# A change to a kernel

A Trainium2 kernel in Tile. Each change is traced through the code before it is run; then its result is given, and at the end why.

## The inputs

From the reference program:

~~~python
D_MODEL = 1024
BATCH = 1
SEQ = 2048
DEPTH = 1
HEAD_DIM = 64
D_MIX = D_MODEL
D_ATTN = D_MIX // 2
D_SGU = D_MIX - D_ATTN
N_ATTN_HEADS = D_ATTN // HEAD_DIM
N_SGU_GROUPS = D_SGU // HEAD_DIM
SGU_GROUP_DIM = D_SGU // N_SGU_GROUPS
D_IN_PROJ = 3 * D_ATTN + 2 * D_SGU
DILATED_BRANCHES = ((128, 1), (512, 4), (2048, 16))
SGU_CHUNK = 128
D_FF = 4 * D_MODEL
N_REL_BUCKETS = 32
REL_MAX_DISTANCE = 1024
RMS_EPS = 1e-6
LN_EPS = 1e-5
NEG_INF = -1e30
kernel_name = "hymba_dilated_attn_gmlp_sandwich"
_drawn_inputs = setup_inputs
def setup_inputs(seed: int = 0) -> dict:
    key = jax.random.key(seed)
    ks = jax.random.split(key, 16)
    f32 = jnp.float32
    def nrm(k, shape, scale):
        return jax.random.normal(k, shape, f32) * scale
    def gain(k, shape):
        return 1.0 + 0.05 * jax.random.normal(k, shape, f32)
    return {
        "x": jax.random.normal(ks[0], (BATCH, SEQ, D_MODEL), f32),
        "g_pre_mix": gain(ks[1], (DEPTH, D_MODEL)),
        "w_in": nrm(ks[2], (DEPTH, D_MODEL, D_IN_PROJ), D_MODEL ** -0.5),
        "sgu_ln_g": gain(ks[3], (DEPTH, D_SGU)),
        "sgu_ln_b": nrm(ks[4], (DEPTH, D_SGU), 0.02),
        "sgu_w": nrm(ks[5], (DEPTH, N_SGU_GROUPS, SGU_CHUNK, SGU_CHUNK), SGU_CHUNK ** -0.5),
        "sgu_b": gain(ks[6], (DEPTH, N_SGU_GROUPS, SGU_CHUNK)),
        "w_out": nrm(ks[7], (DEPTH, D_MIX, D_MODEL), D_MIX ** -0.5),
        "g_post_mix": gain(ks[8], (DEPTH, D_MODEL)),
        "g_pre_ffn": gain(ks[9], (DEPTH, D_MODEL)),
        "w_ff1": nrm(ks[10], (DEPTH, D_MODEL, D_FF), D_MODEL ** -0.5),
        "w_ff2": nrm(ks[11], (DEPTH, D_FF, D_MODEL), D_FF ** -0.5),
        "g_post_ffn": gain(ks[12], (DEPTH, D_MODEL)),
        "rel_bias": nrm(ks[13], (N_REL_BUCKETS, N_ATTN_HEADS), 0.5),
    }
def setup_inputs(seed=0):
    import zlib
    import numpy as np
    out = dict(_drawn_inputs(seed))
    spreads = {}
    factors = {'sgu_ln_b': 5.746}
    for name, (base, spread) in spreads.items():
        noise = np.random.default_rng([zlib.crc32(name.encode()), seed]).standard_normal(out[name].shape)
        drawn = base * np.exp(spread * noise) if base else spread * noise
        out[name] = __import__('jax').numpy.asarray(drawn.astype(out[name].dtype))
    for name, factor in factors.items():
        out[name] = (out[name] * factor).astype(out[name].dtype)
    return out
~~~

## The kernel

This version passes the check below. Parts that the changes do not touch are left out, as marked.

~~~python
import math
from contextlib import ExitStack
import concourse.bass as bass
import concourse.tile as tile
from concourse import mybir
from concourse.masks import make_identity
from concourse._compat import with_exitstack
F32 = mybir.dt.float32
F32R = mybir.dt.float32r
BF16 = mybir.dt.bfloat16
AF = mybir.ActivationFunctionType
ALU = mybir.AluOpType
PSUM = bass.MemoryType.PSUM
DRAM = bass.MemoryType.DRAM
P = 128
S = 2048
D = 1024
NH = 8
DH = 64
FF = 4096
RMS_EPS = 1e-6
LN_EPS = 1e-5
NEG = -1e30
VPAD = 256
DILS = (1, 4, 16)
class Ctx:
    pass
def in_order(tc, start, names):
    last = {}
    for i in tc.nc.cur_bb.bb.instructions[start:]:
        e = str(i.engine).split(".")[-1]
        if e not in names:
            continue
        if e in last:
            tc.add_manual_dep(i, last[e].name,
                              mybir.DependencyInfo(mybir.DependencyClass.NoSync, mybir.DependencyReason.DATA),
                              reason="order")
        last[e] = i
def f32(ap):
    return ap.bitcast(F32)
def split_sbuf(nc, src, hi, lo, scale=None):
    if scale is not None:
        nc.scalar.activation(hi, src, AF.Copy, scale=scale)
        nc.vector.scalar_tensor_tensor(lo, src, scale, f32(hi), ALU.mult, ALU.subtract)
        return
    nc.scalar.copy(hi, src)
    nc.vector.tensor_tensor(lo, src, f32(hi), ALU.subtract)
def piece(nc, c, src, scale=None):
    raw = c.rp.tile([P, 512], F32, name="wraw", tag=c.rtag, bufs=c.nraw)
    nc.sync.dma_start(raw, src)
    wh = c.wp.tile([P, 512], F32R, name="wh", tag="wh")
    wl = c.wp.tile([P, 512], F32R, name="wl", tag="wl")
    split_sbuf(nc, raw, wh, wl, scale)
    return wh, wl
def split_psum(nc, ps, hi, lo, scale=None):
    if scale is None:
        nc.scalar.copy(hi, ps)
        nc.vector.tensor_tensor(lo, ps, f32(hi), ALU.subtract)
    else:
        nc.scalar.activation(hi, ps, AF.Copy, scale=scale)
        nc.vector.scalar_tensor_tensor(lo, ps, scale, f32(hi), ALU.mult, ALU.subtract)
def mm3(nc, out, lh, ll, rh, rl, start=False, stop=False):
    nc.tensor.matmul(out, lhsT=lh, rhs=rl, start=start, stop=False)
    nc.tensor.matmul(out, lhsT=ll, rhs=rh, start=False, stop=False)
    nc.tensor.matmul(out, lhsT=lh, rhs=rh, start=False, stop=stop)
def rstd_pow(nc, out, ms, eps, c):
    nc.gpsimd.tensor_scalar(out, ms, eps, None, ALU.add)
    nc.gpsimd.tensor_tensor(out, out, c.mhalf[:, 0:1], ALU.pow)
def bcast_row(nc, pool, row, n, name, tag=None):
    t = pool.tile([P, n], F32, name=name, tag=tag or name, bufs=1)
    nc.sync.dma_start(t, row.partition_broadcast(P))
    return t
def bias_tables(tc, c, a, oh, pool, psum):
    nc = tc.nc
    rb = pool.tile([33, NH], F32, name="rb", tag="rb", bufs=1)
    nc.gpsimd.memset(rb, 1.0)
    nc.sync.dma_start(rb[0:32, :], a["rel_bias"])
    for br in range(3):
        sl = slice(br * 384, (br + 1) * 384)
        ohs = pool.tile([33, 384], F32, name="ohs", tag="ohs", bufs=1)
        nc.sync.dma_start(ohs, oh[:, sl])
        tabs = pool.tile([NH, 384], F32, name="tabs", tag="tabs", bufs=1)
        t = psum.tile([P, 512], F32, name="tb", tag="tp")
# ... lines 84 to 88 left out
def fload(nc, c, src):
    raw = c.fk.tile([P, 4, P], F32, name="fr", tag="fr", bufs=3)
    nc.sync.dma_start(raw, src)
    return raw
def fsplit(nc, c, raw):
    hi = c.fk.tile([P, 4, P], F32R, name="xh", tag="xh", bufs=2)
    lo = c.fk.tile([P, 4, P], F32R, name="xl", tag="xl", bufs=2)
    nc.gpsimd.tensor_scalar(hi, raw, 1.0, 0.0, ALU.mult, ALU.add)
    nc.gpsimd.tensor_tensor(lo, raw, f32(hi), ALU.subtract)
    return hi, lo
def qk_tiles(c):
    return [c.qk.tile([P, S], F32R, name=n, tag=n) for n in ("qs", "ks")]
def qk_load(nc, c, h, qs, ks, k):
    e, rows = k // 2, slice((k // 2) * DH, (k // 2) * DH + DH)
    r = slice((h % 2) * DH, (h % 2) * DH + DH)
    if k % 2 == 0:
        nc.sync.dma_start(f32(qs[rows]), f32(c.qd[(e + h) % 2][h // 2][r]))
    else:
        nc.sync.dma_start(f32(ks[rows]), f32(c.kd[0][h // 2][r]))
def stage1(tc, c, a, oh):
    nc = tc.nc
    with ExitStack() as ctx:
        hp = ctx.enter_context(tc.tile_pool(name="s1h", bufs=2))
        wk = ctx.enter_context(tc.tile_pool(name="s1k", bufs=2))
        sm = ctx.enter_context(tc.tile_pool(name="s1s", bufs=4))
        pm = ctx.enter_context(tc.tile_pool(name="s1p", bufs=6, space=PSUM))
        pt = ctx.enter_context(tc.tile_pool(name="s1t", bufs=2, space=PSUM))
        c.rp, c.rtag, c.nraw = wk, "wraw", 6
        zctx = ExitStack()
        zp = zctx.enter_context(tc.tile_pool(name="s1z", bufs=2, side="right"))
        x2 = a["x"][0]
        def new_h():
            hh = hp.tile([P, 8, 512], F32R, name="hh", tag="hh")
            hl = hp.tile([P, 8, 512], F32R, name="hl", tag="hl")
            return hh, hl
        def prep(h, blk, i):
            hh, hl = h
            r0 = blk * 512 + i * P
            xt = wk.tile([P, D], F32, name="xt", tag="xt", bufs=4)
            nc.sync.dma_start(xt, x2[r0:r0 + P, :])
            jk = wk.tile([P, D], BF16, name="jk", tag="jk", bufs=1)
            ms = sm.tile([P, 1], F32, name="ms", tag="ms")
            nc.scalar.activation(jk, xt, AF.Square, scale=1.0 / 32.0, accum_out=ms)
            rs = sm.tile([P, 1], F32, name="rs", tag="rs")
            rstd_pow(nc, rs, ms, RMS_EPS, c)
            if blk < 2:
                nc.vector.tensor_scalar(xt, xt, rs, None, ALU.mult)
            else:
                nc.scalar.activation(xt, xt, AF.Copy, scale=rs)
            ht = wk.tile([P, 8, P], F32, name="ht", tag="ht")
            ts = slice(i * P, (i + 1) * P)
            for j in range(2):
                t = pt.tile([P, 512], F32, name="tp", tag="tp")
                for k in range(4):
                    kc = 4 * j + k
                    nc.tensor.transpose(t[:, k * P:(k + 1) * P], xt[:, kc * P:(kc + 1) * P], c.ident)
                split_psum(nc, t.rearrange("p (k t) -> p k t", k=4), hh[:, 4 * j:4 * j + 4, ts], hl[:, 4 * j:4 * j + 4, ts])
            nc.gpsimd.tensor_tensor(ht, f32(hh[:, :, ts]), f32(hl[:, :, ts]), ALU.add)
            nc.scalar.dma_start(c.hd[4 * blk + i], ht)
        def prep_all(blk):
            h = new_h()
            for i in range(4):
                prep(h, blk, i)
            return h
        win = a["w_in"][0]
        def wpiece(col0, kc):
            return piece(nc, c, win[kc * P:(kc + 1) * P, col0:col0 + 512], scale=c.gmix[:, kc:kc + 1])
        def wload(col0):
            return [wpiece(col0, kc) for kc in range(8)]
        def banks():
            return [pm.tile([P, 512], F32, name=f"mm{i}", tag="mm") for i in range(4)]
        def chan_major(ws, h):
            hh, hl = h
            bs = banks()
            for kc in range(8):
                wh, wl = ws[kc]
                for m in range(4):
                    cs = slice(m * P, (m + 1) * P)
                    mm3(nc, bs[m], wh[:, cs], wl[:, cs], hh[:, kc, :], hl[:, kc, :], kc == 0, kc == 7)
            return bs
        def tok_major(ws, h, by_tile=False):
            hh, hl = h
            bs = banks()
            order = [(kc, m) for kc in range(8) for m in range(4)]
            if by_tile:
                order.sort(key=lambda x: x[1])
            for kc, m in order:
                ts = slice(m * P, (m + 1) * P)
                mm3(nc, bs[m], hh[:, kc, ts], hl[:, kc, ts], *ws[kc], kc == 0, kc == 7)
            return bs
        def do_v(ws, h, blk, by_tile=False):
            for m, b in enumerate(tok_major(ws, h, by_tile)):
                vt = wk.tile([P, NH, 2 * DH], F32R, name="vt", tag="vt", bufs=3)
                bv = b.rearrange("p (h d) -> p h d", h=NH)
                split_psum(nc, bv, vt[:, :, 0:DH], vt[:, :, DH:])
                r0 = blk * 512 + m * P
                nc.sync.dma_start(f32(c.vd[VPAD + r0:VPAD + r0 + P]), f32(vt))
        def do_qk(ws, h, blk, dst, scale):
            for m, b in enumerate(chan_major(ws, h)):
                e2 = wk.tile([P, 2, 512], F32R, name="e2", tag="vt", bufs=3)
# ... lines 189 to 200 left out
        def do_zv(ws, h):
            vh = zp.tile([P, 4, 512], F32R, name="vh", tag="vh")
            vl = zp.tile([P, 4, 512], F32R, name="vl", tag="vl")
            for m, b in enumerate(tok_major(ws, h)):
                z = zp.tile([P, 512], F32, name="z", tag="z")
                nc.scalar.activation(z, b, AF.Gelu_apprx_tanh)
                st = sm.tile([P, nc.vector.BN_STATS_DIM], F32, name="st", tag="st")
                nc.vector.bn_stats(st, z)
                mv = sm.tile([P, nc.vector.BN_AGGR_DIM], F32, name="mv", tag="mv")
                nc.vector.bn_aggr(mv, st)
                rs = sm.tile([P, 1], F32, name="rs2", tag="rs2")
# ... lines 212 to 217 left out
        def do_sgu(v, blk):
            vh, vl = v
            u = zp.tile([P, 4, 512], F32, name="u", tag="u", bufs=1)
            for j in range(4):
                ps = pm.tile([P, 512], F32, name="sg", tag="mm")
# ... lines 223 to 234 left out
        wsh = zp.tile([P, 8, P], F32R, name="wsh", tag="wsh", bufs=1)
        wsl = zp.tile([P, 8, P], F32R, name="wsl", tag="wsl", bufs=1)
        bT = zp.tile([P, 8], F32, name="bT", tag="bT", bufs=1)
        def consts():
            wr = wk.tile([P, 8, P], F32, name="wr", tag="xt", bufs=4)
            nc.sync.dma_start(wr, a["sgu_w"][0].rearrange("g t s -> t g s"))
            for j in range(2):
                t = pt.tile([P, 512], F32, name="tpw", tag="tp")
# ... lines 243 to 246 left out
            br = wk.tile([8, P], F32, name="br", tag="br", bufs=1)
            nc.sync.dma_start(br, a["sgu_b"][0])
            t = pt.tile([P, 512], F32, name="tpb", tag="tp")
            nc.tensor.transpose(t[:, 0:8], br, c.ident[0:8, 0:8])
            nc.vector.tensor_copy(bT, t[:, 0:8])
        def gates(ws, hs, b0, w_next, between=None):
            v = do_zv(ws, hs[0])
            if between:
                between()
            w = wload(w_next)
            v2 = do_zv(ws, hs[1])
            do_sgu(v, b0)
            do_qk(w, hs[0], b0, c.qd, 0.125)
            do_sgu(v2, b0 + 1)
            return w
# ... lines 262 to 275 left out
        zeros = wk.tile([P, NH, 2 * DH], F32, name="zeros", tag="vt", bufs=3)
# ... lines 277 to 297 left out
        c.qk = c.fctx.enter_context(tc.tile_pool(name="s2q", bufs=2, side="right"))
        c.fk = c.fctx.enter_context(tc.tile_pool(name="s2fk", bufs=2, side="right"))
        c.unit = [c.hd[i, :, 4 * hf:4 * hf + 4, :] for i in range(16) for hf in range(2)]
# ... lines 301 to 306 left out
def stage2(tc, c, a):
    nc = tc.nc
    LEAD = 2
    with ExitStack() as ctx:
        cst = ctx.enter_context(tc.tile_pool(name="s2c", bufs=1))
        vp = ctx.enter_context(tc.tile_pool(name="s2v", bufs=2))
        pp = ctx.enter_context(tc.tile_pool(name="s2p", bufs=25))
        tp = ctx.enter_context(tc.tile_pool(name="s2t", bufs=2))
        wk = ctx.enter_context(tc.tile_pool(name="s2k", bufs=2))
        sm = ctx.enter_context(tc.tile_pool(name="s2s", bufs=2))
        ctx.enter_context(c.fctx)
        fk = c.fk
        c.rp, c.rtag, c.nraw = fk, "fr", 3
        ps_s = ctx.enter_context(tc.tile_pool(name="s2ps", bufs=2, space=PSUM))
        ps_t = ctx.enter_context(tc.tile_pool(name="s2pt", bufs=3, space=PSUM))
        ps_o = ctx.enter_context(tc.tile_pool(name="s2po", bufs=1, space=PSUM))
        ps_f = ctx.enter_context(tc.tile_pool(name="s2pf", bufs=2, space=PSUM))
        dr = ctx.enter_context(tc.tile_pool(name="s2d", bufs=2, space=DRAM))
# ... lines 325 to 327 left out
        def loadb(o, br):
            off, n = (127, 256) if br < 2 else (191, 128)
            t = o.b[br] = wk.tile([P, n], F32, name=f"bias{br}", tag=f"bias{br}", bufs=1)
            ap = c.bt[o.h, 0:1, br * 384 + off:br * 384 + off + n]
            nc.sync.dma_start(t, bass.AP(ap.tensor, ap.offset, [[3 * 384, P], [1, n]]))
        def paced(f, *args):
            ins = nc.cur_bb.bb.instructions
            at = len(ins)
            r = f(*args)
            pe = next((i for i in reversed(ins[:at]) if str(i.engine).split(".")[-1] == "PE"), None)
            if pe is not None:
                for i in ins[at:]:
                    if "DMA" in type(i).__name__:
                        tc.add_manual_dep(i, pe.name,
                                          mybir.DependencyInfo(mybir.DependencyClass.Sync, mybir.DependencyReason.DATA),
                                          reason="pace")
            return r
        def load(h):
            o = Head()
            m, r = h // 2, slice((h % 2) * DH, (h % 2) * DH + DH)
            o.h = h
            o.qs, o.ks = (c.qs, c.ks) if h == 0 else qk_tiles(c)
            o.kl = cst.tile([P, S], F32R, name="kl", tag="kl", bufs=2)
            o.nm = sm.tile([P, 3, 16], F32, name="nm", tag="nm")
            o.dn = sm.tile([P, 3, 16], F32, name="dn", tag="dn")
            o.p, o.s, o.t, o.v, o.b, o.qg = {}, {}, {}, {}, {}, {}
            def part(k):
                if k < 4:
                    qk_load(nc, c, h, o.qs, o.ks, k)
                else:
                    for rows in (slice(0, DH), slice(DH, P)):
                        nc.sync.dma_start(f32(o.kl[rows]), f32(c.kd[1][m][r]))
            o.part = part
            return o
        def loadv(o, br):
            vh = c.vd[:, o.h, :]
            v = vp.tile([P, 20, P], F32R, name="v", tag="v")
# ... lines 365 to 367 left out
            elif br == 1:
                v = o.v[br] = v.rearrange("p (r c) d -> p r c d", r=4)
                v4 = vh.rearrange("(l r) d -> l r d", r=4)
                for k in range(5):
                    nc.sync.dma_start(f32(v[:, :, k, :]), f32(v4[P * k:P * k + P]))
            else:
                o.v[br] = v[:, 0:16, :]
                nc.sync.dma_start(f32(v[:, 0:16, :]), f32(vh[VPAD:VPAD + S].rearrange("(p r) d -> p r d", r=16)))
        def regroup(o, g):
            t = o.qg[g] = cst.tile([P, 4, P], F32R, name="qg", tag="qg", bufs=2)
            n = 16 if g < 4 else 4
            q = f32(o.qs).rearrange("p (l r) -> p r l", r=n)
            src = q[:, 4 * g:4 * g + 4, :] if g < 4 else q[:, g - 4, :].rearrange("p (j l) -> p j l", j=4)
            nc.gpsimd.tensor_copy(t, src)
        def queries(o, br, i):
            if br == 0:
                return o.qs[:, i * P:(i + 1) * P]
            return o.qg[4 * (2 - br) + i // 4][:, i % 4, :]
        def keys(t, br, i, lo, hi):
            v = t.rearrange("p (r l) -> p r l", r=4)
            if br == 0:
                return v[:, :, lo // 4:hi // 4]
            if br == 1:
                return v[:, i // 4, lo:hi]
            return v[:, i % 4].rearrange("p (l a) -> p a l", a=4)[:, i // 4, :]
        def col(br, i):
            return i if br != 1 else (i % 4) * 4 + i // 4
        def window(br, i):
            if br == 2:
                return 0, P, 0
            nb = 16 if br == 0 else 4
            j = i % nb
            lo, hi = (64 if j == 0 else 0), (192 if j == nb - 1 else 256)
            return lo, hi, P * j - 64
        def blocks(g, w2):
            br, k = 2 - g // 4, g % 4
            if br < 2:
                return [(br, 4 * k + 2 * w2 + e, 256 * e, 256) for e in range(2)]
            return [(br, 4 * k + e, P * e, P) for e in range(4)]
        def halves(g):
            return 2 if g >= 4 else 1
        def scores(o, g, w2):
            ps = ps_s.tile([P, 512], F32, name="s", tag="s")
            todo = []
            for br, i, at, wd in blocks(g, w2):
                lo, hi, base = window(br, i)
                so = ps[:, at + lo:at + hi]
                out = so.rearrange("p (r l) -> p r l", r=4) if br == 0 else so
                ql = queries(o, br, i)
                nc.tensor.matmul(out, lhsT=ql, rhs=keys(o.kl, br, i, base + lo, base + hi), start=True, stop=False)
                nc.tensor.matmul(out, lhsT=ql, rhs=keys(o.ks, br, i, base + lo, base + hi), start=False, stop=True)
                todo.append((br, i, at, lo, hi, so))
            o.s[g, w2] = todo
        def maxima(o, g, w2):
            p = o.p[g, w2] = pp.tile([P, 512], F32, name="p", tag="p")
            for br, i, at, lo, hi, so in o.s.pop((g, w2)):
                cc = col(br, i)
                if lo:
# ... lines 426 to 429 left out
                if br == 0:
                    so = so.rearrange("p (r l) -> p l r", r=4)
                    po, bo = (x.rearrange("p (l r) -> p l r", r=4) for x in (po, bo))
                nc.vector.tensor_tensor_reduce(po, so, bo, -1.0, 1e38, ALU.add, ALU.min, o.nm[:, br, cc:cc + 1])
        def to_positions(src, y, tag, q=(nc.sync, nc.sync)):
            t = ps_s.tile([P, 512], F32, name="tx", tag="s")
            st = sm.tile([16, P], F32, name="st" + tag, tag="st")
            x2 = dr.tile([S], F32, name="x2" + tag, tag="x2" + tag)
            nc.sync.dma_start(x2.rearrange("(j p r) -> p j r", j=4, r=4),
                              src[:, 1, :].rearrange("p (j r) -> p j r", r=4))
            nc.tensor.transpose(t[0:16, 0:P], src[:, 0, :], c.ident)
            nc.vector.tensor_copy(st, t[0:16, 0:P])
            x1 = dr.tile([S], F32, name="x1" + tag, tag="x1" + tag)
            q[0].dma_start(x1.rearrange("(t p) -> t p", p=P), st)
            q[1].dma_start(y[:, 1, :], x2.rearrange("(p c) -> p c", c=16))
            q[1].dma_start(y[:, 0, :], x1.rearrange("(p c) -> p c", c=16))
        def exchange(o):
            y = sm.tile([P, 2, 16], F32, name="y", tag="y")
            to_positions(o.nm, y, "a")
            yield
            o.m = sm.tile([P, 3, 16], F32, name="m", tag="m")
            mm = o.m[:, 2, :]
            nc.vector.tensor_tensor(mm, y[:, 0, :], y[:, 1, :], ALU.min)
            nc.vector.tensor_tensor(mm, mm, o.nm[:, 2, :], ALU.min)
            zt = sm.tile([16, P], F32, name="zt", tag="zt")
            z = dr.tile([S], F32, name="z", tag="z")
            nc.sync.dma_start(z.rearrange("(p c) -> p c", c=16), mm)
            nc.sync.dma_start(o.m[:, 1, :].rearrange("p (j r) -> p j r", r=4),
                              z.rearrange("(j p r) -> p j r", j=4, r=4))
            nc.sync.dma_start(zt, z.rearrange("(t p) -> t p", p=P))
            yield
            t = ps_s.tile([P, 512], F32, name="tz", tag="s")
            nc.tensor.transpose(t[:, 0:16], zt, c.ident[0:16, 0:16])
            nc.vector.tensor_copy(o.m[:, 0, :], t[:, 0:16])
        def denominators(o):
            y = sm.tile([P, 2, 16], F32, name="yd", tag="yd")
            last = o.h == NH - 1
            to_positions(o.dn, y, "b", (nc.scalar, nc.sync) if last else (nc.sync, nc.sync))
            yield
            d = sm.tile([P, 16], F32, name="d", tag="d")
            nc.vector.tensor_tensor(d, y[:, 0, :], y[:, 1, :], ALU.add)
            nc.vector.tensor_tensor(d, d, o.dn[:, 2, :], ALU.add)
            nc.vector.reciprocal(d, d)
            nc.sync.dma_start(c.rd[o.h].rearrange("(p c) -> p c", c=16), d)
        def exps(o, g, w2):
            p = o.p[g, w2]
            for br, i, at, wd in blocks(g, w2):
                lo, hi, _ = window(br, i)
                cc = col(br, i)
                nc.scalar.activation(p[:, at + lo:at + hi], p[:, at + lo:at + hi], AF.Exp, bias=o.m[:, br, cc:cc + 1],
                                     scale=-1.0, accum_out=o.dn[:, br, cc:cc + 1])
        def transposes(o, g, w2):
            p = o.p.pop((g, w2))
            if w2 == 0:
                n = 512 * halves(g)
                o.t[g] = [tp.tile([P, n], F32R, name=x, tag=x) for x in ("th", "tl")]
            ps = ps_t.tile([P, 512], F32, name="t", tag="t")
            for w in range(4):
                sl = slice(w * P, (w + 1) * P)
                nc.tensor.transpose(ps[:, sl], p[:, sl], c.ident)
            o.s[g, w2, "t"] = ps
        def upper(o, g, w2):
            nc.scalar.copy(o.t[g][0][:, 512 * w2:512 * w2 + 512], o.s[g, w2, "t"])
        def lower(o, g, w2):
            th, tl = (x[:, 512 * w2:512 * w2 + 512] for x in o.t[g])
            nc.vector.tensor_tensor(tl, o.s.pop((g, w2, "t")), f32(th), ALU.subtract)
        def values(o, g):
            br, k = 2 - g // 4, g % 4
            if g == 0:
                o.acc = wk.tile([P, S], F32, name="acc", tag="acc", bufs=1)
            th, tl = o.t.pop(g)
            ops = o.s[g, "o"] = ps_o.tile([P, 512], F32, name="o", tag="o")
            if br < 2:
                v = o.v[br]
                todo = []
                for ch in (1, 3, 2, 0, 4):
                    vc = v[:, 4 * k + ch, :] if br == 0 else v[:, k, ch, :]
                    todo.append((vc, slice(max(0, 256 * ch - P), min(1024, 256 * ch + P)),
                                 slice(max(0, P * (ch - 1)), min(512, P * (ch + 1)))))
            else:
                todo = [(o.v[br][:, 4 * k + w, :], slice(w * P, (w + 1) * P), slice(w * P, (w + 1) * P))
                        for w in range(4)]
            for z, (vc, sl, so) in enumerate(todo):
                nc.tensor.matmul(ops[:, so], lhsT=vc, rhs=tl[:, sl], start=z == 0, stop=False)
                nc.tensor.matmul(ops[:, so], lhsT=vc, rhs=th[:, sl], start=False, stop=z == len(todo) - 1)
        def gather(o, g):
            br, k = 2 - g // 4, g % 4
            ops = o.s.pop((g, "o"))
            if br == 2:
                av = o.acc.rearrange("p (l r) -> p r l", r=16)[:, 4 * k:4 * k + 4, :]
                nc.scalar.copy(av, ops.rearrange("p (r l) -> p r l", r=4))
            elif br == 1:
                av = o.acc.rearrange("p (l r) -> p r l", r=4)[:, k, :]
                nc.vector.tensor_tensor(av, ops, av, ALU.add)
            else:
                sl = slice(512 * k, 512 * k + 512)
                av = o.acc[:, sl] if k < 3 else wk.tile([P, 512], F32, name="av", tag="av", bufs=1)
                nc.vector.tensor_tensor(av, ops, o.acc[:, sl], ALU.add)
                lo = wk.tile([DH, 512], F32, name="lo", tag="lo", bufs=1)
                nc.sync.dma_start(lo, av[DH:P])
                later(2 * step + 3, combine(o, av, lo, sl), ())
        def combine(o, av, lo, sl):
            nc.gpsimd.tensor_tensor(lo, lo, av[0:DH], ALU.add)
            nc.gpsimd.dma_start(c.od[o.h * DH:(o.h + 1) * DH, sl], lo)
            return
            yield
        def out_piece(row, n):
            return piece(nc, c, a["w_out"][0][row:row + P, n * 512:(n + 1) * 512])
        def gate():
            ws, c.wo = c.wu, []
            units, nxt, raw = c.unit + [c.sgd[0], c.sgd[1]], c.xs, c.raw
            def tail(i, u, s):
                nc.scalar.activation(u, u, AF.Tanh, scale=math.sqrt(2.0 / math.pi))
                nc.vector.scalar_tensor_tensor(u, u, 1.0, s, ALU.add, ALU.mult)
                yield 0
                t = ps_f.tile([P, 512], F32, name="ft", tag="f")
                for j in range(4):
                    nc.tensor.transpose(t[:, j * P:(j + 1) * P], u[:, j * P:(j + 1) * P], c.ident)
                yield 4 * 107
                g = fk.tile([P, 512], F32, name="g", tag="fs", bufs=1)
                nc.scalar.copy(g, t)
                nc.sync.dma_start(c.sgd[i], g.rearrange("p (j t) -> p j t", j=4))
            todo, ws2 = [], []
            TA, TB, FS = 2, 5, 1
            for i in range(16):
                ps = ps_f.tile([P, 512], F32, name="f", tag="f")
                for hf in range(2):
                    xh, xl = nxt
                    for k in range(4):
# ... lines 559 to 566 left out
                        if kc == TA and todo:
                            rest = tail(*todo.pop())
                            next(rest)
                        if kc == TB:
                            if i > 0:
                                yield from rest
                            s = fk.tile([P, 512], F32, name="fs", tag="fs", bufs=1)
                            nc.sync.dma_start(s, c.sd[i])
                u = fk.tile([P, 512], F32, name="fu", tag="fu", bufs=1)
                nc.scalar.activation(u, ps, AF.Square, scale=math.sqrt(0.044715))
                nc.vector.scalar_tensor_tensor(u, u, 1.0, ps, ALU.add, ALU.mult)
                nc.vector.scalar_tensor_tensor(s, ps, 0.5, s, ALU.mult, ALU.mult)
                yield 0
                todo.append((i, u, s))
            for i in range(16):
                xh, xl = nxt
                for n in range(2):
                    ps = ps_f.tile([P, 512], F32, name="f2", tag="f")
                    for k in range(4):
                        mm3(nc, ps, xh[:, k, :], xl[:, k, :], *ws2[4 * n + k], k == 0, k == 3)
                        if n == 0 and k == TA and todo:
                            rest = tail(*todo.pop())
                            next(rest)
                        if i == 0 and n == 1 and k == 1:
                            yield from rest
                        if n == 0 and k == FS and raw is not None:
                            nxt = fsplit(nc, c, raw)
                            raw = fload(nc, c, c.sgd[i + 2]) if i + 2 < 16 else None
                        if i == 15:
                            c.wo.append(out_piece(k * P, n))
                        yield 3 * 213
                    ot = fk.tile([P, 512], F32, name="ot", tag=("fs", "fu")[n], bufs=1)
                    nc.scalar.copy(ot, ps)
                    nc.sync.dma_start(c.part[i * P:(i + 1) * P, n * 512:(n + 1) * 512], ot)
        NG = 12
        STEPS = NH * NG + NG + LEAD + 2
        heads = {}
        fill = gate()
        PRE, POST = 8 * 1000.0, 4 * 1000.0
        FT = 16 * (24 * 213 + 4 * 107) + 16 * 24 * 213
        done = [0.0]
        def filler(upto):
            while done[0] < upto * FT:
                t = next(fill, None)
                if t is None:
                    return
                done[0] += t
        jobs = {}
        def later(at, gen, gaps):
            k = 0
            parts = gen
            def run():
                nonlocal k
                if next(parts, 0) is None:
                    k += 1
                    jobs.setdefault(at + sum(gaps[:k]), []).append(run)
            jobs.setdefault(at, []).append(run)
        FR = (0.35, 0.6, 0.85, 1.0)
# ... lines 625 to 628 left out
        cost = [0.0] * STEPS
        for s_ in range(NH * NG):
            g = s_ % NG
            cost[s_] += 860
            cost[s_ + NG + LEAD + 1] += 436 * halves(g)
            cost[s_ + NG + LEAD + 2] += 1080 if g >= 4 else 860
        lo_, hi_ = 0.0, 20000.0
        for _ in range(50):
            mid = (lo_ + hi_) / 2
            lo_, hi_ = (mid, hi_) if sum(max(0.0, mid - x) for x in cost) < FT - PRE - POST else (lo_, mid)
        plan = [PRE]
        for x in cost:
            plan.append(plan[-1] + max(0.0, lo_ - x))
        XG, ZG, DG, LQ = 3, 6, 5, 3
        VL = 0
        filler(PRE / FT)
        for step in range(STEPS):
            sa, sb, st, sv = step, step - NG - LEAD, step - NG - LEAD - 1, step - NG - LEAD - 2
            ga = gb = gt = gv = -1
            if sa < NH * NG:
                ha, ga = divmod(sa, NG)
                if ha + 1 < NH:
                    if ga == LQ:
                        heads[ha + 1] = load(ha + 1)
                    if LQ <= ga < LQ + 5:
                        paced(heads[ha + 1].part, ga - LQ)
                nb = {1: (ha, 1), 4: (ha, 0), 9: (ha + 1, 2)}.get(ga)
                if nb and nb[0] < NH:
                    paced(loadb, heads[nb[0]], nb[1])
                hn, gn = divmod(sa + 1, NG)
                if hn < NH and gn < 8:
                    regroup(heads[hn], gn)
            for br in range(3):
                x = sb - 4 * (2 - br) + VL
                if x >= 0 and x % NG == 0 and x // NG < NH:
                    paced(loadv, heads[x // NG], br)
            if 0 <= sb < NH * NG:
                hb, gb = divmod(sb, NG)
            if 0 <= st < NH * NG:
                ht, gt = divmod(st, NG)
            if 0 <= sv < NH * NG:
                hv, gv = divmod(sv, NG)
            frac = lambda q: (plan[step] + q * (plan[step + 1] - plan[step])) / FT
            A = lambda f, w2: ga >= 0 and w2 < halves(ga) and f(heads[ha], ga, w2)
            B = lambda f, w2: gb >= 0 and w2 < halves(gb) and f(heads[hb], gb, w2)
            T = lambda f, w2: gt >= 0 and w2 < halves(gt) and f(heads[ht], gt, w2)
# ... lines 675 to 685 left out
            if gb == NG - 1:
                later(2 * step + (2 if hb == NH - 1 else 4), denominators(heads[hb]), (DG,))
            T(lower, 0)
            for run in jobs.pop(2 * step, []):
                run()
            T(transposes, 1)
# ... lines 692 to 696 left out
            if ga == NG - 1:
                later(2 * step + 2, exchange(heads[ha]), (XG, ZG))
            for run in jobs.pop(2 * step + 1, []):
                run()
            filler(frac(FR[3]))
        while jobs:
            for run in jobs.pop(min(jobs)):
                run()
        for _ in fill:
            pass
        in_order(tc, start, ("PE", "Activation"))
def stage3(tc, c, a, out):
# ... lines 709 to 712 left out
    with ExitStack() as ctx:
        cst = ctx.enter_context(tc.tile_pool(name="s3c", bufs=1))
        hp = ctx.enter_context(tc.tile_pool(name="s3h", bufs=1))
        wk = ctx.enter_context(tc.tile_pool(name="s3k", bufs=2))
        sm = ctx.enter_context(tc.tile_pool(name="s3s", bufs=4))
        pm = ctx.enter_context(tc.tile_pool(name="s3p", bufs=6, space=PSUM))
        pt = ctx.enter_context(tc.tile_pool(name="s3t", bufs=2, space=PSUM))
        dr = ctx.enter_context(tc.tile_pool(name="s3d", bufs=1, space=DRAM))
        c.rp, c.rtag, c.nraw = wk, "wraw", 4
        x1d = [dr.tile([1024, D], F32, name=f"x1d{e}", tag=f"x1d{e}") for e in range(2)]
        def meansq(src):
            jk = wk.tile([P, D], BF16, name="jk3", tag="jk3", bufs=1)
            ms = sm.tile([P, 1], F32, name="ms3", tag="ms3")
            nc.scalar.activation(jk, src, AF.Square, scale=1.0 / 32.0, accum_out=ms)
            rs = sm.tile([P, 1], F32, name="rs3", tag="rs3")
            rstd_pow(nc, rs, ms, RMS_EPS, c)
            return rs
        def prep(x1, hh, hl, i):
            normed(x1)
            turned(x1, hh, hl, i)
        def normed(x1):
            rs = meansq(x1)
            nc.scalar.activation(x1, x1, AF.Copy, scale=rs)
        def turned(x1, hh, hl, i):
            for j in range(2):
                t = pt.tile([P, 512], F32, name="tp3", tag="tp3")
                for k in range(4):
                    kc = 4 * j + k
                    nc.tensor.transpose(t[:, k * P:(k + 1) * P], x1[:, kc * P:(kc + 1) * P], c.ident)
                split_psum(nc, t.rearrange("p (k t) -> p k t", k=4), hh[:, 4 * j:4 * j + 4, i * P:(i + 1) * P],
                           hl[:, 4 * j:4 * j + 4, i * P:(i + 1) * P])
        def new_h():
            hh = hp.tile([P, 8, 1024], F32R, name="hh3", tag="hh3")
            hl = hp.tile([P, 8, 1024], F32R, name="hl3", tag="hl3")
            return hh, hl
        h = new_h()
        fpa = ctx.enter_context(tc.tile_pool(name="s3f", bufs=2))
        def ff1_unit(h, ws, c0, es, fs, pool):
            hh, hl = h
            bs = [pm.tile([P, 512], F32, name=f"f{m}", tag="mm3") for m in range(2 * len(es))]
            for kc in range(8):
                wh, wl = ws[kc]
                for m, b in enumerate(bs):
                    k, e = divmod(m, len(es))
                    cs = slice(c0 + k * P, c0 + (k + 1) * P)
                    ts = slice(es[e] * 512, (es[e] + 1) * 512)
                    mm3(nc, b, wh[:, cs], wl[:, cs], hh[:, kc, ts], hl[:, kc, ts], kc == 0, kc == 7)
                yield
            for k in range(2):
                if len(fs) == k:
                    fs.append(tuple(pool.tile([P, 1024], F32R, name=x, tag=x) for x in ("fh", "fl")))
                fh, fl = fs[k]
                for e in range(len(es)):
                    ts = slice(es[e] * 512, (es[e] + 1) * 512)
                    sq = wk.tile([P, 512], F32, name="sq", tag="sq")
                    nc.scalar.activation(sq, bs[k * len(es) + e], AF.Relu)
                    nc.gpsimd.tensor_tensor(sq, sq, sq, ALU.mult)
                    split_sbuf(nc, sq, fh[:, ts], fl[:, ts])
        def load2(g):
            return [[piece(nc, c, w2[(4 * g + k) * P:(4 * g + k + 1) * P, n * 512:(n + 1) * 512]) for k in range(4)]
                    for n in range(2)]
        with ExitStack() as octx:
            op = octx.enter_context(tc.tile_pool(name="s3o", bufs=8, side="right"))
            rctx = octx.enter_context(ExitStack())
            om = rctx.enter_context(tc.tile_pool(name="s3m", bufs=3, side="right"))
            orp = rctx.enter_context(tc.tile_pool(name="s3r", bufs=4, side="right"))
            gmix = bcast_row(nc, cst, a["g_post_mix"][0:1], D, "gmix", "gain")
            def first(kc, pr):
                raw = wk.tile([P, 512], F32, name="wraw", tag="wraw", bufs=c.nraw)[:, 0:256]
                nc.sync.dma_start(raw, w1[kc * P:(kc + 1) * P, pr * 256:(pr + 1) * 256])
                wh = op.tile([P, 256], F32R, name="w1h", tag="w1h")
                wl = op.tile([P, 256], F32R, name="w1l", tag="w1l")
                split_sbuf(nc, raw, wh, wl, c.gffn[:, kc:kc + 1])
                return wh, wl
            def operand(i):
                sl = slice(i * P, (i + 1) * P)
                fa = om.tile([P, 4, P], F32, name="fa", tag="fa")
                fr = om.tile([P, 4, P], F32, name="fr", tag="fr")
                nc.sync.dma_start(fa, c.od[:, sl].rearrange("(k p) s -> p k s", p=P))
                rv = c.rd[:, sl].rearrange("(k e) s -> e k s", e=2)
                for e in range(2):
                    nc.sync.dma_start(fr[e * DH:(e + 1) * DH], rv[e].partition_broadcast(DH))
                mh = om.tile([P, 4, P], F32R, name="mh", tag="mh")
                ml = om.tile([P, 4, P], F32R, name="ml", tag="ml")
                nc.gpsimd.tensor_tensor(fa, fa, fr, ALU.mult)
                split_sbuf(nc, fa, mh, ml)
                return mh, ml
            def rest(i):
                r = orp.tile([P, D], F32, name="r", tag="r")
                nc.sync.dma_start(r, c.part[i * P:(i + 1) * P, :])
                xt = wk.tile([P, D], F32, name="xt3", tag="xt3", bufs=3)
                nc.sync.dma_start(xt, x2[i * P:(i + 1) * P, :])
                return r, xt
            def post(i, r, xt):
                rs = meansq(r)
                nc.vector.scalar_tensor_tensor(r, r, rs, gmix, ALU.mult, ALU.mult)
                nc.vector.tensor_tensor(r, r, xt, ALU.add)
                nc.scalar.dma_start(x1d[i // 8][(i % 8) * P:(i % 8 + 1) * P, :], r)
            ahead, near, behind = 2, 2, 1
            ops = [operand(i) for i in range(ahead)]
            rx = [rest(i) for i in range(near)]
            old, wa, wb, fs0 = [], [], [], []
            for i in range(16):
                if i + ahead < 16:
                    ops.append(operand(i + ahead))
                if i + near < 16:
                    rx.append(rest(i + near))
                if 1 <= i < 5:
                    wa += [first(kc, 0) for kc in range(2 * i - 2, 2 * i)]
                (mh, ml), (r, xt) = ops.pop(0), rx.pop(0)
                if i in (5, 9):
                    unit = ff1_unit(h, wa, 0, (i // 9,), fs0, fpa)
                steps = {5: 3, 6: 3, 7: 3, 9: 2, 10: 2, 11: 2, 12: 3}.get(i, 0)
                for n in range(2):
                    b = pm.tile([P, 512], F32, name="mo", tag="mm3")
                    ns = slice(n * 512, (n + 1) * 512)
                    for kc in range(4):
                        mm3(nc, b, mh[:, kc, :], ml[:, kc, :], *c.wo[4 * n + kc], kc == 0, kc == 3)
                    nc.vector.tensor_tensor(r[:, ns], b, r[:, ns], ALU.add)
                    for _ in range((steps + 1 - n) // 2):
                        next(unit, None)
                post(i, r, xt)
                if len(old) == behind:
                    prep(*old.pop(0))
                if i < 8:
                    old.append((r, h[0], h[1], i))
                if i >= 13:
                    wb += [first(kc, 1) for kc in range(len(wb), (3, 6, 8)[i - 13])]
            rctx.close()
            v0 = load2(0)
            fpb = ctx.enter_context(tc.tile_pool(name="s3g", bufs=2))
            fs1 = []
            for _ in ff1_unit(h, wb, 0, (0, 1), fs1, fpb):
                pass
        gpost = bcast_row(nc, cst, a["g_post_ffn"][0:1], D, "gpost", "gain")
        with ExitStack() as fctx:
            ap_ = fctx.enter_context(tc.tile_pool(name="s3a", bufs=1, side="right"))
            def load1(g):
                return [piece(nc, c, w1[kc * P:(kc + 1) * P, g * 512:(g + 1) * 512], scale=c.gffn[:, kc:kc + 1])
                        for kc in range(8)]
            def ff1(h, ws):
                fs = []
                for pr, pool in enumerate((fpa, fpb)):
                    two = []
                    for _ in ff1_unit(h, ws, 2 * pr * P, (0, 1), two, pool):
                        pass
                    fs += two
                return fs
            def ff2(fs, ws, acc, first, last, done):
                groups = [[(n, 4 * q + m) for m in range(4)] for n in range(2) for q in range(2)]
                if last:
                    groups = [[(n, m) for m in range(2) for n in range(2)]] + [[(n, m) for n in range(2)] for m in range(2, 8)]
                for grp in groups:
                    bs = [pm.tile([P, 512], F32, name=f"g{m}", tag="mm3") for m in range(len(grp))]
                    order = [(k, e) for k in range(4) for e in range(len(grp))]
                    if len(grp) == 2:
                        order.sort(key=lambda x: x[1])
                    for k, e in order:
                        n, m = grp[e]
                        fh, fl = fs[k]
                        ts = slice(m * P, (m + 1) * P)
                        mm3(nc, bs[e], fh[:, ts], fl[:, ts], *ws[n][k], k == 0, k == 3)
                    if last:
                        for e in range(0, len(grp), 2):
                            done(grp[e][1], bs[e:e + 2])
                        continue
                    for b, (n, m) in zip(bs, grp):
                        av = acc[:, m, n * 512:(n + 1) * 512]
                        if first:
                            nc.scalar.copy(av, b)
                        else:
                            nc.vector.tensor_tensor(av, b, av, ALU.add)
            NG = FF // 512
            ws = None
            for half in range(2):
                acc = ap_.tile([P, 8, D], F32, name="acc3", tag="acc3")
                def done(i, bs):
                    x1 = wk.tile([P, D], F32, name="xf", tag="xt3", bufs=3)
                    rows = slice(i * P, (i + 1) * P)
                    nc.sync.dma_start(x1, x1d[half][rows, :])
                    jk = wk.tile([P, D], BF16, name="jk3", tag="jk3", bufs=1)
                    ms = sm.tile([P, 2], F32, name="ms4", tag="ms4")
                    y = ap_.tile([P, D], F32, name="y", tag="y", bufs=1)
                    for n, b in enumerate(bs):
                        ns = slice(n * 512, (n + 1) * 512)
                        av = acc[:, i, ns]
                        nc.vector.tensor_tensor(av, b, av, ALU.add)
                        nc.scalar.activation(jk[:, ns], av, AF.Square, scale=1.0 / 32.0, accum_out=ms[:, n:n + 1])
                        nc.vector.tensor_tensor(y[:, ns], av, gpost[:, ns], ALU.mult)
                    rs = sm.tile([P, 1], F32, name="rs4", tag="rs4")
                    nc.gpsimd.tensor_scalar(rs, ms[:, 0:1], ms[:, 1:2], RMS_EPS, ALU.add, ALU.add)
                    nc.gpsimd.tensor_tensor(rs, rs, c.mhalf[:, 0:1], ALU.pow)
                    for n in range(2):
                        ns = slice(n * 512, (n + 1) * 512)
                        nc.vector.scalar_tensor_tensor(x1[:, ns], y[:, ns], rs, x1[:, ns], ALU.mult, ALU.add)
                        nc.sync.dma_start(out2[half * 1024 + i * P:half * 1024 + (i + 1) * P, ns], x1[:, ns])
                    if half == 0 and i < 7:
                        turned(nx.pop(0), hn[0], hn[1], i + 1)
                        if i + 3 < 8:
                            nx.append(next_in(i + 3))
                def next_in(i):
                    x1 = ap_.tile([P, D], F32, name="xp", tag="xp", bufs=2)
                    nc.sync.dma_start(x1, x1d[1][i * P:(i + 1) * P, :])
                    normed(x1)
                    return x1
                hn = None
                for g in range(NG):
                    v, fs = (v0, fs0 + fs1) if half == g == 0 else (load2(g), ff1(h, ws))
                    last = g == NG - 1
                    if not last or half == 0:
                        ws = load1((g + 1) % NG)
                    if last and half == 0:
                        hn = new_h()
                        turned(next_in(0), hn[0], hn[1], 0)
                        nx = [next_in(1), next_in(2)]
                    ff2(fs, v, acc, g == 0, last, done)
                h = hn
def onehot():
# ... lines 931 to 943 left out
def scratch(c, mk):
    c.vd = mk("vd", [S + 2 * VPAD, NH, 2 * DH])
    c.qd = [[mk(f"qd{e}{m}", [P, S]) for m in range(4)] for e in range(2)]
    c.kd = [[mk(f"kd{e}{m}", [P, S]) for m in range(4)] for e in range(2)]
    c.hd = mk("hd", [16, P, 8, P], F32)
    c.sd = mk("sd", [16, P, 512], F32)
    c.sgd = mk("sgd", [16, P, 4, P], F32)
    c.part = mk("part", [S, D], F32)
    c.tab = mk("tab", [NH, 3 * 384], F32)
    c.bt = mk("bt", [NH, P, 3 * 384 + 1], F32)
    c.od = mk("od", [512, S], F32)
    c.rd = mk("rd", [NH, S], F32)
def common(ctx, tc, c):
    nc = tc.nc
    cp = ctx.enter_context(tc.tile_pool(name="common", bufs=1))
    c.cp = cp
    c.ident = cp.tile([P, P], F32, name="ident", tag="ident")
    make_identity(nc, c.ident)
    c.mhalf = cp.tile([P, 48], F32, name="mhalf", tag="mhalf")
    nc.gpsimd.memset(c.mhalf, -0.5)
def gains(nc, c, a):
    g = c.cp.tile([P, 2, 8], F32, name="gain", tag="gain")
    c.gmix, c.gffn = g[:, 0, :], g[:, 1, :]
    for v, n in ((c.gmix, "g_pre_mix"), (c.gffn, "g_pre_ffn")):
        nc.sync.dma_start(v, a[n][0].rearrange("(k p) -> p k", p=P))
@with_exitstack
def hymba_kernel(ctx, tc, a, oh, out):
    c = Ctx()
    common(ctx, tc, c)
    dp = ctx.enter_context(tc.tile_pool(name="scratch", bufs=1, space=DRAM))
    scratch(c, lambda n, s, dt=F32R: dp.tile(s, dt, name=n, tag=n))
    c.wp = ctx.enter_context(tc.tile_pool(name="weights", bufs=8))
    c.fctx = ExitStack()
    gains(tc.nc, c, a)
    stage1(tc, c, a, oh)
    stage2(tc, c, a)
    stage3(tc, c, a, out)
_INS = ["x", "g_pre_mix", "w_in", "sgu_ln_g", "sgu_ln_b", "sgu_w", "sgu_b", "w_out", "g_post_mix",
        "g_pre_ffn", "w_ff1", "w_ff2", "g_post_ffn", "rel_bias"]
_OUTS = [((1, S, D), "float32")]
def kernel(**inputs):
# ... lines 985 to 991 left out
    for name in _INS:
        arr = _np.ascontiguousarray(inputs[name])
        arrays[f"in_{name}_dram"] = arr
        args[name] = nc.dram_tensor(f"in_{name}_dram", arr.shape, _mybir.dt.from_np(arr.dtype),
                                    kind="ExternalInput").ap()
    arrays["in_onehot_dram"] = onehot()
    oh = nc.dram_tensor("in_onehot_dram", (33, 3 * 384), F32, kind="ExternalInput").ap()
    outs = []
    for i, (shape, dtype) in enumerate(_OUTS):
        dt = _mybir.dt.from_np(_np.dtype(dtype))
        outs.append(nc.dram_tensor(f"out_{i}_dram", shape, dt, kind="ExternalOutput").ap())
# ... lines 1003 to 1008 left out
~~~

## The check

Each version is built for the chip and then run in the instruction-level simulator with its race detector on. The run must end, and the outputs must be finite and agree with the reference within bounds. A version can fail by a data race, a semaphore race, a deadlock, NaN or inf, wrong values, a read of memory that it has not written, or a refusal by the build. The simulator fills memory that was never written with NaN and refuses most reads of bytes that still belong to an earlier tile. Tile gives a tile its slot at its first write; tiles of one tag take their slots in the order in which the code first writes them, while other ready work may be reordered; a deadlock over slots is found when the kernel is built.

## Change 1, to the kernel above

~~~diff
--- before.py
+++ after.py
@@ -451,7 +451,7 @@
             mm = o.m[:, 2, :]
             nc.vector.tensor_tensor(mm, y[:, 0, :], y[:, 1, :], ALU.min)
             nc.vector.tensor_tensor(mm, mm, o.nm[:, 2, :], ALU.min)
-            zt = sm.tile([16, P], F32, name="zt", tag="zt")
+            zt = sm.tile([16, P], F32, name="zt", tag="st")
             z = dr.tile([S], F32, name="z", tag="z")
             nc.sync.dma_start(z.rearrange("(p c) -> p c", c=16), mm)
             nc.sync.dma_start(o.m[:, 1, :].rearrange("p (j r) -> p j r", r=4),
@@ -462,7 +462,7 @@
             nc.tensor.transpose(t[:, 0:16], zt, c.ident[0:16, 0:16])
             nc.vector.tensor_copy(o.m[:, 0, :], t[:, 0:16])
         def denominators(o):
-            y = sm.tile([P, 2, 16], F32, name="yd", tag="yd")
+            y = sm.tile([P, 2, 16], F32, name="yd", tag="y")
             last = o.h == NH - 1
             to_positions(o.dn, y, "b", (nc.scalar, nc.sync) if last else (nc.sync, nc.sync))
             yield
@@ -523,14 +523,12 @@
                 nc.vector.tensor_tensor(av, ops, av, ALU.add)
             else:
                 sl = slice(512 * k, 512 * k + 512)
-                av = o.acc[:, sl] if k < 3 else wk.tile([P, 512], F32, name="av", tag="av", bufs=1)
+                av = o.acc[:, sl] if k < 2 else wk.tile([P, 512], F32, name="av", tag="av", bufs=2)
                 nc.vector.tensor_tensor(av, ops, o.acc[:, sl], ALU.add)
-                lo = wk.tile([DH, 512], F32, name="lo", tag="lo", bufs=1)
-                nc.sync.dma_start(lo, av[DH:P])
-                later(2 * step + 3, combine(o, av, lo, sl), ())
-        def combine(o, av, lo, sl):
-            nc.gpsimd.tensor_tensor(lo, lo, av[0:DH], ALU.add)
-            nc.gpsimd.dma_start(c.od[o.h * DH:(o.h + 1) * DH, sl], lo)
+                nc.sync.dma_start(c.od[o.h * DH:(o.h + 1) * DH, sl], av[0:DH])
+                later(2 * step + (3 if o.h < NH - 1 else 2), combine(o, av, sl), ())
+        def combine(o, av, sl):
+            nc.gpsimd.dma_start(c.od[o.h * DH:(o.h + 1) * DH, sl], av[DH:P], accum_op=ALU.add)
             return
             yield
         def out_piece(row, n):
@@ -546,7 +544,7 @@
                 for j in range(4):
                     nc.tensor.transpose(t[:, j * P:(j + 1) * P], u[:, j * P:(j + 1) * P], c.ident)
                 yield 4 * 107
-                g = fk.tile([P, 512], F32, name="g", tag="fs", bufs=1)
+                g = fk.tile([P, 512], F32, name="g", tag="g", bufs=1)
                 nc.scalar.copy(g, t)
                 nc.sync.dma_start(c.sgd[i], g.rearrange("p (j t) -> p j t", j=4))
             todo, ws2 = [], []
@@ -602,7 +600,7 @@
         STEPS = NH * NG + NG + LEAD + 2
         heads = {}
         fill = gate()
-        PRE, POST = 8 * 1000.0, 4 * 1000.0
+        PRE, POST = 8 * 1000.0, 14 * 1000.0
         FT = 16 * (24 * 213 + 4 * 107) + 16 * 24 * 213
         done = [0.0]
         def filler(upto):
@@ -727,9 +725,6 @@
             rs = sm.tile([P, 1], F32, name="rs3", tag="rs3")
             rstd_pow(nc, rs, ms, RMS_EPS, c)
             return rs
-        def prep(x1, hh, hl, i):
-            normed(x1)
-            turned(x1, hh, hl, i)
         def normed(x1):
             rs = meansq(x1)
             nc.scalar.activation(x1, x1, AF.Copy, scale=rs)
@@ -775,7 +770,7 @@
             op = octx.enter_context(tc.tile_pool(name="s3o", bufs=8, side="right"))
             rctx = octx.enter_context(ExitStack())
             om = rctx.enter_context(tc.tile_pool(name="s3m", bufs=3, side="right"))
-            orp = rctx.enter_context(tc.tile_pool(name="s3r", bufs=4, side="right"))
+            orp = rctx.enter_context(tc.tile_pool(name="s3r", bufs=5, side="right"))
             gmix = bcast_row(nc, cst, a["g_post_mix"][0:1], D, "gmix", "gain")
             def first(kc, pr):
                 raw = wk.tile([P, 512], F32, name="wraw", tag="wraw", bufs=c.nraw)[:, 0:256]
@@ -808,7 +803,7 @@
                 nc.vector.scalar_tensor_tensor(r, r, rs, gmix, ALU.mult, ALU.mult)
                 nc.vector.tensor_tensor(r, r, xt, ALU.add)
                 nc.scalar.dma_start(x1d[i // 8][(i % 8) * P:(i % 8 + 1) * P, :], r)
-            ahead, near, behind = 2, 2, 1
+            ahead, near, behind = 2, 2, 2
             ops = [operand(i) for i in range(ahead)]
             rx = [rest(i) for i in range(near)]
             old, wa, wb, fs0 = [], [], [], []
@@ -820,9 +815,9 @@
                 if 1 <= i < 5:
                     wa += [first(kc, 0) for kc in range(2 * i - 2, 2 * i)]
                 (mh, ml), (r, xt) = ops.pop(0), rx.pop(0)
-                if i in (5, 9):
-                    unit = ff1_unit(h, wa, 0, (i // 9,), fs0, fpa)
-                steps = {5: 3, 6: 3, 7: 3, 9: 2, 10: 2, 11: 2, 12: 3}.get(i, 0)
+                if i in (6, 10):
+                    unit = ff1_unit(h, wa, 0, (i // 10,), fs0, fpa)
+                steps = {6: 3, 7: 3, 8: 2, 9: 1, 10: 3, 11: 3, 12: 3}.get(i, 0)
                 for n in range(2):
                     b = pm.tile([P, 512], F32, name="mo", tag="mm3")
                     ns = slice(n * 512, (n + 1) * 512)
@@ -831,13 +826,15 @@
                     nc.vector.tensor_tensor(r[:, ns], b, r[:, ns], ALU.add)
                     for _ in range((steps + 1 - n) // 2):
                         next(unit, None)
+                if len(old) == behind or i == 9:
+                    turned(*old.pop(0))
+                if 0 < i <= 8:
+                    normed(old[-1][0])
                 post(i, r, xt)
-                if len(old) == behind:
-                    prep(*old.pop(0))
                 if i < 8:
                     old.append((r, h[0], h[1], i))
                 if i >= 13:
-                    wb += [first(kc, 1) for kc in range(len(wb), (3, 6, 8)[i - 13])]
+                    wb += [first(kc, 1) for kc in range(len(wb), (2, 5, 8)[i - 13])]
             rctx.close()
             v0 = load2(0)
             fpb = ctx.enter_context(tc.tile_pool(name="s3g", bufs=2))
~~~

### Trace

1. The hunks, in order.
- H1: `zt` moves to tag "st" (pool `sm`, bufs=2, [16,128] fp32), shared with `st` of `to_positions`.
- H2: `yd` moves to tag "y" (bufs=2, [128,2,16]), shared with `y` of `exchange`.
- H3: `av` is a separate tile for k=2,3 (bufs 2); `lo` is gone; `av[0:DH]` goes to `c.od` by a sync DMA, `av[DH:P]` by a later gpsimd DMA with `accum_op=ALU.add`.
- H4: `g` gets its own tag "g" in `fk` instead of "fs".
- H5: POST 4000 to 14000, filler pacing.
- H6: `prep` removed in stage3.
- H7: `orp` bufs 4 to 5.
- H8: `behind` 2; units start at i=6,10; new `steps`; `turned` and `normed` split; `wb` counts (2,5,8).

2. H1, H2: can a slot wait close a cycle? Job index is 2*step or 2*step+1. `exchange(h)` is queued at step 12h+11, so its parts run at 24h+24, 24h+27, 24h+33 (gaps 3, 6). `denominators(h)`: sb=12h+11, step 12h+25, parts at 24h+54 and 24h+59; for h=7 at 220 and 225.
Tag "st", head 0 onwards: sta(0) at 24, read by its DMA at 24; zt(0) written at 27, read by the transpose at 33; sta(1) 48; zt(1) written 51, read 57; stb(0) 54; sta(2) 72; zt(2) 75. At 54 the live tiles are zt(1) and stb(0): two. stb(0) takes the slot of sta(1), whose reader was issued at 48. sta(2) comes at 72, after zt(1) is read at 57. Last: zt(7) 195 to 201, stb(6) 198, stb(7) 220. Never three live.
Tag "y": y(0) 24 to 27, y(1) 48 to 51, yd(0) 54 to 59, y(2) 72 to 75. Every tile's readers precede in code the write two tiles later. No cycle forms.

3. H3, values. Before: od = av[64:128] + av[0:64]. Now `nc.sync.dma_start(c.od[...], av[0:DH])` writes the rows, then the accumulating DMA adds `av[DH:P]`. Shapes [64,512] on both sides, fp32 to fp32. The Trainium skill, "DMA: Bandwidth & Descriptors", allows accumulate only from GpSimd, which is the issuing engine here, and warns that an accumulating DMA must wait for the earlier DMA's semaphore. Are the two ordered? `c.od` is a pool tile (`dp.tile(s, dt, name=n, tag=n)`), the plain write is first in code, and the accumulate names the same bytes as destination, so Tile places the wait on that dependency. Each destination element is named once. Code order: `gather` at step s queues `combine` at 2s+3, or 2s+2 for h=7, both popped in step s+1. Last trip: sv=95, step 111, STEPS=96+12+2+2=112; index 224 is drained by `while jobs`. Stage3's `fa` load comes after in code and reads the same tile.

4. H3, slots. `av` for head h: k=2 at g=10, k=3 at g=11, two slots; the next head's pair comes 12 steps later, after both combines. For k=0,1 `av` is `o.acc[:, sl]` (g=8,9), combined one step later; the next `acc` (bufs=1) is first written by `gather` at g=0, after those reads in code. Space: `av` +2 KiB, `lo` −2 KiB, `g` +2 KiB, `zt` −1 KiB, `yd` −256 B. Net under 1 KiB.

5. H4. `g` is written by `nc.scalar.copy(g, t)` and read by its DMA at once; bufs=1 waits only on the previous DMA. Reading `c.sgd[i + 2]` against the write of `c.sgd[15]` is fixed inside the generator. Part of `gate` is left out.

6. H5 changes only how `plan` spreads filler; `for _ in fill` finishes the remainder. Filler uses `ps_f` and `fk` tags whose allocation order among themselves is that of the generator; `piece` raws share tag "fr" within it too. `in_order` chains PE and ACT in code order, and code order stays a valid sequential execution.

7. H8, the loop by hand (turned, normed, append):
- i=0: old empty; append r0.
- i=1: normed(r0); append r1.
- i=2: len 2, turned(r0); normed(r1); append r2.
- i=4: turned r2. i=5: turned r3.
- i=7: turned r5, normed r6, append r7.
- i=8: old=[r6,r7]; turned r6; normed(old[-1]=r7).
- i=9: `i == 9` pops r7, turned. Old is empty afterwards; len 0 is not 2.
Each tile is normed once, after its `post`, and turned one trip later. `normed` overwrites r in place after the `x1d` DMA read it: write after read on a pool tile, ordered by Tile. The removed `prep` of stage3 has no other caller; stage1 defines its own.

8. Does a unit read `hh` before it is written? i=6: `6 // 10 = 0`, columns 0:512, tiles 0 to 3, last turned at i=5. i=10: es=(1,), tiles 4 to 7, last turned at i=9. Both precede. `wa` is full after i=4. Each unit needs 9 `next` calls (8 yields plus the evacuation). Calls per trip are (s+1)//2 + s//2 = s. First unit: 3+3+2+1=9, the last at i=9, n=0. Second: 3+3+3=9. The evacuation runs both times, so fs0 holds 2 pairs in `fpa` (bufs 2).

9. PSUM tag "mm3", 6 slots. A unit holds 2 banks from i=6 to 9; between come `mo` tiles: up to 8, each released by the DVE add right after. The slots come from the free pool, so 4 rotate. The second unit's banks follow at i=10, after the first evacuation. `tp3` use is unchanged per `turned`.

10. Tag "r", 5 slots. At the top of trip i, `rest(i+2)` loads; r(i−2) is turned later in trip i. Live: i−2 to i+2, five tiles. r(i+2) takes the slot of r(i−3), turned in trip i−1. At i=9: r7 and r9 to r11, four. Tag "xt3", 3 slots: xt(i+2) needs xt(i−1), read by `post(i−1)` in the previous trip. Fits exactly.

11. `wb`: i=13 range(0,2), i=14 range(2,5), i=15 range(5,8): 8 pieces. Tags w1h/w1l have 8 slots, freed by the second unit's matmuls, issued by i=12.

12. H7 space per partition in KiB during this loop: weights 32; common about 0.8; gain 4; hh3+hl3 64; wk: jk3 2, wraw 8, xt3 12, sq 4 = 26; fpa 16; op 16; om 24; orp 20. Sum about 202.8. In bytes: 202×1024=206848, plus common 512+192+64 and small `sm` tiles, about 207900, against about 212,800 (the Trainium skill, "SBUF — State Buffer", about 208 KiB usable). About 5000 bytes remain. The later phase of the passing code (142.8+16 fpb+32+4+8 = 202.8) reaches the same total.

13. Weighing. No fault is certain. The riskiest new access is the accumulating DMA into `c.od`, closed by the earlier plain write to the same pool tile, which Tile orders. Remaining risks are tight SBUF space and the shared tags, which counted out within their slots. The forecast is a pass.

Verdict before the run: it passes the check (chance of passing: 77 in 100).

### Result

The version passed the check.

## Why change 1 passed

A near version read memory that it had not written, or went out of bounds:

~~~text
RuntimeError: Attempt to read data for sbuf tensor hl3_9950 (id: 1309) accessed memory that's potentially conflicting with
  - v_8692 (line 364, id: 1168)
~~~

From that version to this one:

~~~diff
--- before.py
+++ after.py
@@ -827,5 +827,5 @@
                     for _ in range((steps + 1 - n) // 2):
                         next(unit, None)
-                if len(old) == behind:
+                if len(old) == behind or i == 9:
                     turned(*old.pop(0))
                 if 0 < i <= 8:
~~~

The change holds because every column block of `hh3`/`hl3` is written by `turned` before a unit reads it; this rule comes from the code. With `behind` at 2, tile j is turned in trip j+2, and `old.append` stops at `i < 8`. Trip 8 pops tile 6 and leaves only tile 7, so `len(old) == behind` is never true again. `or i == 9` pops tile 7 in trip 9, one trip before the second `ff1_unit` (`i // 10` = 1) reads columns 512:1024.

The near version lacks that clause, so columns 896:1024 are never written. `mm3` opens with `rhs=rl`, here `hl[:, kc, ts]`, which fits the refused read of `hl3_9950`; those bytes still belonged to the stage2 tile `v_8692`. The message names no instruction; the reader is likely the first matmul of that unit in trip 10. The original kernel was safe because `behind` was 1 and trip 8 popped tile 7.

The other exposed place is the accumulating DMA into `c.od`. The Trainium skill, "DMA: Bandwidth & Descriptors", requires it to wait for the earlier DMA's completion; `c.od` is a pool tile, so Tile places that wait. Its behaviour on a chip is not run.

The trace in hindsight. Steps 7 and 8 decided it: "`i == 9` pops r7" ahead of the unit at i=10. Step 13 ranked the accumulating DMA as riskiest, while the near version broke at this clause.

Step 9 is false in "between come `mo` tiles: up to 8": 6 fall between the first unit's first bank write and its evacuation, 5 for the second; the conclusion stands.

Steps 3 and 4 rested on the left-out call site of `gather`, steps 5 and 6 on the left-out part of `gate`; step 3 assumed Tile's wait before the accumulate. The result settles SBUF space and the slot counts at build, and the `c.od` ordering in the simulator only.

To carry over. When a change deepens the lag of a queue drained by a test such as `len(old) == behind` while appends stop at a fixed trip, run the last trips by hand and check that every entry is popped before the first read of what it writes.
